# A change to a kernel

A Trainium2 kernel in Tile for eight cores. Each change is traced through the code before it is run; then its result is given, and at the end why.

## The inputs

From the reference program:

~~~python
D_MODEL = 1024
BATCH = 1
SEQ = 512
DEPTH = 2
DEC_BATCH = 1
DEC_SEQ = 512
PAST_LEN = 128
HEAD_DIM = 64
GRID_W = 64
NA_HEADS = 4
NA_WIN_H = 8
NA_WIN_W = 16
SW_HEADS = 4
SW_KV_HEADS = 2
SW_HALF_WINDOW = 128
SW_BLOCK = 128
DIL_PAIRS = ((128, 1), (512, 4), (2048, 16))
DIL_HEADS_PER_GROUP = 2
DIL_HEADS = DIL_HEADS_PER_GROUP * len(DIL_PAIRS)
DIFF_HEADS = 4
DIFF_HALF = HEAD_DIM // 2
DIFF_Q_BLOCK = 128
T5_BUCKETS = 32
T5_MAX_DIST = 128
T5_B0 = 0
T5_C0 = T5_B0 + SW_HEADS
T5_D0 = T5_C0 + DIL_HEADS
T5_HEADS = T5_D0 + DIFF_HEADS
A_W = 3 * NA_HEADS * HEAD_DIM
B_W = (SW_HEADS + 2 * SW_KV_HEADS) * HEAD_DIM
C_W = 3 * DIL_HEADS * HEAD_DIM
D_W = 3 * DIFF_HEADS * HEAD_DIM
PROJ_WIDTH = A_W + B_W + C_W + D_W
SPLIT_POINTS = (A_W, A_W + B_W, A_W + B_W + C_W)
MIX_WIDTH = (NA_HEADS + SW_HEADS + DIL_HEADS + DIFF_HEADS) * HEAD_DIM
D_FF = 2816
RMS_EPS = 1e-6
NEG_INF = -1e30
kernel_name = 'hybrid_parallel_heads_bidir_encoder'
_drawn_inputs = setup_float32
def setup_float32(seed: int = 0) -> dict:
    key = jax.random.key(0)
    ks = jax.random.split(key, 24)
    D = D_MODEL
    def nrm(k, shape, scale):
        return jax.random.normal(k, shape, jnp.float32) * scale
    return {
        'x_prompt': nrm(ks[0], (BATCH, SEQ, D), 1.0),
        'x_sample': nrm(ks[1], (DEC_BATCH, DEC_SEQ, D), 1.0),
        'c_prompt': nrm(ks[2], (BATCH, D), 1.0),
        'c_sample': nrm(ks[3], (DEC_BATCH, D), 1.0),
        'norm_attn_g': 1.0 + nrm(ks[4], (DEPTH, D), 0.05),
        'norm_ffn_g': 1.0 + nrm(ks[5], (DEPTH, D), 0.05),
        'w_ada': nrm(ks[6], (DEPTH, D, 6 * D), 0.5 * D ** -0.5),
        'b_ada': nrm(ks[7], (DEPTH, 6 * D), 0.02),
        'w_in': nrm(ks[8], (DEPTH, D, PROJ_WIDTH), D ** -0.5),
        'qkn_a': 1.0 + nrm(ks[9], (DEPTH, 2, HEAD_DIM), 0.05),
        'qkn_b': 1.0 + nrm(ks[10], (DEPTH, 2, HEAD_DIM), 0.05),
        'qkn_c': 1.0 + nrm(ks[11], (DEPTH, 2, HEAD_DIM), 0.05),
        'qkn_d': 1.0 + nrm(ks[12], (DEPTH, 2, DIFF_HALF), 0.05),
        'rpb_a': nrm(ks[13], (DEPTH, NA_HEADS, 2 * NA_WIN_H - 1, 2 * NA_WIN_W - 1), 0.1),
        'sink_b': nrm(ks[14], (DEPTH, SW_HEADS), 0.5),
        't5_table': nrm(ks[15], (T5_BUCKETS, T5_HEADS), 0.1),
        'lam_d': nrm(ks[16], (DEPTH, 4, DIFF_HALF), 0.1),
        'subln_d': 1.0 + nrm(ks[17], (DEPTH, HEAD_DIM), 0.05),
        'w_out': nrm(ks[18], (DEPTH, MIX_WIDTH, D), MIX_WIDTH ** -0.5),
        'w_up': nrm(ks[19], (DEPTH, D, 2 * D_FF), D ** -0.5),
        'conv_w': nrm(ks[20], (DEPTH, 3, 2 * D_FF), 0.3) + jnp.array([0.0, 1.0, 0.0], jnp.float32)[None, :, None],
        'conv_b': nrm(ks[21], (DEPTH, 2 * D_FF), 0.02),
        'w_down': nrm(ks[22], (DEPTH, D_FF, D), D_FF ** -0.5),
    }
def setup_float32(seed=0):
    import zlib
    import numpy as np
    out = dict(_drawn_inputs(seed))
    spreads = {}
    factors = {'norm_attn_g': 8.0,
     'qkn_a': 8.0,
     'qkn_b': 8.0,
     'qkn_c': 8.0,
     'qkn_d': 8.0,
     'rpb_a': 8.0,
     'sink_b': 8.0,
     't5_table': 8.0,
     'lam_d': 8.0,
     'subln_d': 7.085,
     'conv_b': 6.144}
    for name, (base, spread) in spreads.items():
        noise = np.random.default_rng([zlib.crc32(name.encode()), seed]).standard_normal(out[name].shape)
        drawn = base * np.exp(spread * noise) if base else spread * noise
        out[name] = __import__('jax').numpy.asarray(drawn.astype(out[name].dtype))
    for name, factor in factors.items():
        out[name] = (out[name] * factor).astype(out[name].dtype)
    return out
def setup_inputs():
    return {k: jnp.asarray(v).astype(jnp.bfloat16) for k, v in setup_float32(0).items()}
~~~

## The kernel

This version passes the check below. Parts that the changes do not touch are left out, as marked.

~~~python
import math
import numpy as np
import ml_dtypes
from concourse import bass, mybir
from concourse.libnrt import PhysicalAddress, logical_to_physical_core_id
from concourse.replica_groups import get_dma_mask_from_physical
F32 = mybir.dt.float32
F16 = mybir.dt.float16
I32 = mybir.dt.int32
BF = mybir.dt.bfloat16
ACT = mybir.ActivationFunctionType
ALU = mybir.AluOpType
AX = mybir.AxisListType
NARM = 512
NEG = -1e30
EPS = 1e-6
T5_THRESH = (1, 2, 3, 4, 5, 6, 7, 8, 12, 16, 23, 32, 46, 64, 91)
def input_shard_spec():
    return {}
def t5_bucket(rel):
    n = abs(int(rel))
    b = sum(1 for t in T5_THRESH if n >= t)
    return b + (16 if rel > 0 else 0)
# ... lines 24 to 27 left out
    ps = arm.pa.phys
# ... lines 29 to 38 left out
def consts_np():
# ... lines 40 to 53 left out
    oh = np.zeros((32, 1024), np.float32)
    for i in u:
        oh[t5_bucket(d[i]), i] = 1
# ... lines 57 to 94 left out
    return c
def send(cc, sem, src, slot):
    for arm in cc.tc.SwitchCoreId([mybir.EngineType.Pool], n=NARM):
        j, rt = routes(arm)
        cc.remote_dma_fused([
            bass.RemoteDMATransfer(
                dma_engine_mask=m, srcs=[src(jj)],
                dsts=[bass.Dst(slot(j), rid=pa.rid, pnc=pa.pnc, write_sem=sem.sem)])
            for jj, pa, m in rt])
def collective(tc, outs, sems):
    return tc.collective(replica_groups=[list(range(8))], alternate_barrier_sems=True, shared_outs=outs, sems=sems)
def kernel(tc, ins, outs):
# ... lines 107 to 113 left out
    V, S, G, T = nc.vector, nc.scalar, nc.gpsimd, nc.tensor
    cn = consts_np()
    dr = {k: nc.inline_tensor(np.ascontiguousarray(v), name="k_" + k) for k, v in cn.items()}
    with contextlib.ExitStack() as st:
        sb = st.enter_context(tc.sbuf_pool(name="sb", bufs=1))
        wk = st.enter_context(tc.sbuf_pool(name="wk", bufs=2))
        wk4 = st.enter_context(tc.sbuf_pool(name="wk4", bufs=4))
        pmm = st.enter_context(tc.psum_pool(name="pmm", bufs=4))
        pip = st.enter_context(tc.psum_pool(name="pip", bufs=2))
# ... lines 123 to 125 left out
        def mmt():
            return pmm.tile([128, 512], F32, name="mm")
        def ipt():
            return pip.tile([128, 512], F32, name="ip")
        crow = sb.tile([16, 128], BF, name="crow")
        for s, nm in enumerate(("c_prompt", "c_sample")):
            sy.dma_start(out=crow[8 * s:8 * s + 8, :], in_=ins[nm][0, :].rearrange("(k p) -> k p", p=128))
        ident = sb.tile([128, 128], F32, name="ident")
        S.dma_start(out=ident[:], in_=dr["ident"][:, :])
        grow = sb.tile([32, 128], BF, name="grow")
        S.dma_start(out=grow[0:16, :], in_=ins["norm_attn_g"][:, :].rearrange("l (k p) -> (l k) p", p=128))
        S.dma_start(out=grow[16:32, :], in_=ins["norm_ffn_g"][:, :].rearrange("l (k p) -> (l k) p", p=128))
        bada = sb.tile([1, 2, 768], BF, name="mr")
        wada = [None, None]
        def gated(bi, on):
            if on is not None:
                tc.add_manual_dep(bi.ins, on.ins.name, mybir.DependencyInfo(mybir.DependencyClass.Sync, mybir.DependencyReason.DATA),
                                  reason="the load stays behind the exchange")
        def load_ada(l, on=None):
            wada[l] = sb.tile([128, 8, 768], BF, name="wd")
            for hf in range(2):
                gated(sy.dma_start(out=wada[l][:, 4 * hf:4 * hf + 4, :],
                                   in_=ins["w_ada"][l, 512 * hf:512 * hf + 512, bass.ds(pid * 768, 768)].rearrange("(k p) n -> p k n", p=128)), on)
        xin = sb.tile([128, 2, 1024], BF, name="xn")
        for s, nm in enumerate(("x_prompt", "x_sample")):
            sy.dma_start(out=xin[:, s, :], in_=ins[nm][0, bass.ds(j * 128, 128), :].rearrange("(i c) d -> c i d", c=4))
        flag = sb.tile([128, 2], F32, name="flag")
        sy.dma_start(out=flag[:], in_=dr["flag"][bass.ds(pid, 1), :].broadcast_to([128, 2]))
        hsel = sb.tile([16, 640], BF, name="usAB")
# ... lines 155 to 157 left out
        selc = sb.tile([32, 8], F32, name="selc")
        sy.dma_start(out=selc[:], in_=dr["sel"][bass.ds(pid * 32, 32), :])
        wout = sb.tile([128, 9, 1024], BF, name="wout")
        W = {}
        HEADS = ((j * 64, 256), None, (2432 + j * 64, 256), (1280 + hh * 64, 384), (1408 + hh * 64, 384), (1536 + hh * 64, 384))
        def win_part(l, slots, on=None):
            for (t, h) in slots:
                if h == 1:
                    off = 768 + (j * 64 if t == 0 else 256 + 128 * (t - 1) + kv * 64)
                else:
                    off = HEADS[h][0] + HEADS[h][1] * t
                gated(sy.dma_start(out=W["in"][:, :, 6 * t + h, :],
                                   in_=ins["w_in"][l, :, bass.ds(off, 64)].rearrange("(k p) n -> p k n", p=128)), on)
        def new_win():
            W["in"] = sb.tile([128, 8, 18, 64], BF, name="win")
        def load_wout(l, on=None):
            w = ins["w_out"]
            for h, c0, c1, r in ((0, 0, 3, 0), (1, 0, 3, 256), (0, 1, 4, 896), (1, 1, 4, 512), (0, 2, 5, 640), (1, 2, 5, 768),
                                 (0, 6, 7, 128), (1, 6, 7, 384)):
                gated(sy.dma_start(out=wout[64 * h:64 * h + 64, c0:c1 + 1:c1 - c0, :],
                                   in_=w[l, r:r + 128, :].rearrange("(a p) n -> p a n", p=64)), on)
            gated(sy.dma_start(out=wout[:, 8, :], in_=w[l, 1024:1152, :]), on)
        def load_wup(l, on=None):
            w = ins["w_up"]
            wup = W["up"] = sb.tile([128, 8, 2, 640], BF, name="wup")
            wupm = W["upm"] = sb.tile([128, 8, 2, 64], BF, name="wupm")
            for h in range(2):
                gated(sy.dma_start(out=wup[:, :, h, :],
                                   in_=w[l, :, bass.ds(2816 * h + j * 704, 640)].rearrange("(k p) n -> p k n", p=128)), on)
            for h in range(2):
                gated(sy.dma_start(out=wupm[:, :, h, :],
                                   in_=w[l, :, bass.ds(2816 * h + j * 704 + 640, 64)].rearrange("(k p) n -> p k n", p=128)), on)
        def load_wd(l, on=None):
            w = ins["w_down"]
            wd = W["d"] = sb.tile([128, 6, 1024], BF, name="wd")
            gated(sy.dma_start(out=wd[:, 0:5, :], in_=w[l, bass.ds(704 * j, 640), :].rearrange("(c p) n -> p c n", p=128)), on)
            gated(sy.dma_start(out=wd[0:64, 5, :], in_=w[l, bass.ds(704 * j + 640, 64), :]), on)
        new_win()
        win_part(0, [(0, 2), (0, 3), (1, 2), (1, 3)] + [(2, h) for h in range(6)])
        oh = sb.tile([34, 1024], BF, name="g16")
        tT = sb.tile([16, 34], BF, name="tT")
        G.memset(tT[:], 0.0)
        S.dma_start(out=tT[14:16, :], in_=dr["tt"][:, :])
        S.dma_start(out=tT[0:14, 0:32], in_=ins["t5_table"][:, :].rearrange("b h -> h b"))
        S.dma_start(out=oh[:], in_=dr["oh"][:, :])
        ohc = sb.tile([34, 256], BF, name="ohc")
        S.dma_start(out=ohc[:], in_=dr["ohc"][:, :])
        s0 = sb.tile([128, 3, 3], F16, name="s0")
        b0 = sb.tile([38, 3, 2, 128], F16, name="b0")
        qrow = sb.tile([2, 2, 3, 128], BF, name="usD")
        amask = sb.tile([128, 64], BF, name="amask")
        lamr = sb.tile([128, 2, 4, 32], BF, name="lamr")
        sinkr = sb.tile([128, 2], BF, name="sinkr")
        subr = sb.tile([128, 2, 64], BF, name="subr")
# ... lines 212 to 225 left out
        scra = nc.dram_tensor("scr_a", (2, 128 * 1920), BF)
        biasA = sb.tile([128, 14, 64], BF, name="biasA")
        rpbt = sb.tile([128, 15, 31], BF, name="rr")
        def load_rpb(l):
            sy.dma_start(out=rpbt[:].rearrange("p a b -> p (a b)"),
                         in_=ins["rpb_a"][l, bass.ds(j, 1), :, :].rearrange("o a b -> o (a b)").broadcast_to([128, 465]))
        def build_bias_a(l):
            rr = rpbt
            rp = sb.tile([128, 15, 128], BF, name="rp")
            G.memset(rp[:], 0.0)
            G.tensor_copy(rp[0:64, 0:14, 112:128], rr[0:64, 1:15, 0:16])
            G.tensor_copy(rp[0:64, 1:15, 0:15], rr[0:64, 1:15, 16:31])
            G.tensor_copy(rp[64:128, 0:14, 48:79], rr[64:128, 0:14, :])
            sy.dma_start(out=scra[l, :].rearrange("(p f) -> p f", p=128), in_=rp[:].rearrange("p a b -> p (a b)"))
            for c in range(4):
                o = scra[l, 127 + 1919 * c:128 + 1919 * c]
                sy.dma_start(out=biasA[32 * c:32 * c + 32, :, :],
                             in_=bass.AP(tensor=o.tensor, offset=o.offset, ap=[[4 * 1919, 32], [128, 14], [1, 64]]))
        def mask_bias_a():
            G.tensor_tensor(biasA[:], biasA[:], amask[:].unsqueeze(1).broadcast_to([128, 14, 64]), ALU.add)
        wz = wk4.tile([128, 512], F16, name="P")
        V.memset(wz[:], 0.0)
        def warm(n, src, lhs):
            p = ipt()
            for _ in range(n):
                T.matmul(p[:], lhsT=lhs, rhs=src, start=True, stop=True)
        warm(5, wz[:], wz[:, 0:128])
        ident16 = sb.tile([128, 128], F16, name="ident16")
        V.tensor_copy(ident16[:], ident[:])
        one4 = sb.tile([1, 4], F16, name="one4")
        V.memset(one4[:, 0:2], 1.0)
        V.memset(one4[:, 2:4], 0.0)
        def colform(rows, n):
            r32 = wk.tile([n, 128], F32, name="cf%d" % n)
            V.tensor_copy(r32[:], rows)
            p = mmt()
            T.transpose(p[:, 0:n], r32[:], ident[0:n, 0:n])
            return p
        def rsqrt(y, m, shape, tag, eng=None):
            E = eng or V
            t = wk.tile(shape, F32, name="nt" + tag)
# ... lines 267 to 279 left out
        ct = sb.tile([128, 16], F32, name="ct")
        V.tensor_copy(ct[:], cp[:, 0:16])
        ce = sb.tile([128, 16], F32, name="ce")
# ... lines 283 to 286 left out
        sl = sb.tile([128, 8, 4], F16, name="sl")
# ... lines 288 to 290 left out
        gcol = sb.tile([128, 32], F32, name="gcol")
# ... lines 292 to 294 left out
        x = sb.tile([128, 1024], F32, name="x")
        def build_x():
            for hf in range(2):
                cs = slice(512 * hf, 512 * hf + 512)
                S.activation(x[:, cs], xin[:, 0, cs], ACT.Copy, scale=flag[:, 0:1])
                V.scalar_tensor_tensor(x[:, cs], xin[:, 1, cs], flag[:, 1:2], x[:, cs], ALU.mult, ALU.add)
        mall = [None, None]
        modc = [sb.tile([128, 4, 8], F32, name="modc%d" % l) for l in range(2)]
        gates = [[None, None], [None, None]]
        def ada(l):
            msb = sb.tile([4, 768], F32, name="hs")
# ... lines 306 to 313 left out
            ma = mall[l] = sb.tile([32, 768], F32, name="mall%d" % l)
# ... lines 315 to 318 left out
        def build_mod(l):
# ... lines 320 to 323 left out
            pc = wk.tile([128, 8, 6], F32, name="pc")
            V.tensor_copy(pc[:], p[:, 0:48].rearrange("p (o r) -> p r o", o=6))
            pf = pc[:].rearrange("p r o -> p (r o)")
            for i, m in enumerate((0, 1, 3, 4)):
                if i % 2 == 0:
                    V.tensor_copy(modc[l][:, i, :], pf[:, 8 * m:8 * m + 8])
                else:
                    n = i // 2
                    V.scalar_tensor_tensor(modc[l][:, i, :], pf[:, 8 * m:8 * m + 8], 1.0,
                                           gcol[:, 16 * n + 8 * l:16 * n + 8 * l + 8], ALU.add, ALU.mult)
        def build_gates(l, which=((0, 2), (1, 5))):
            ma = mall[l]
            for n, m in which:
                g = sb.tile([128, 1024], F16, name="gate%d" % n)
                c = 0
                while c < 1024:
                    r, o = divmod(1024 * m + c, 768)
                    w = min(768 - o, 1024 - c, 512)
                    p = mmt()
                    T.matmul(p[:, 0:w], lhsT=selc[:, r:r + 1].broadcast_to([32, 128]), rhs=ma[:, o:o + w], start=True, stop=True)
                    S.copy(g[:, c:c + w], p[:, 0:w])
                    c += w
                gates[l][n] = g
        qcol = sb.tile([128, 3, 2], F32, name="qcol")
        nlam = sb.tile([128, 2], F32, name="nlam")
        subg = sb.tile([128, 2, 64], F32, name="subg")
        sink = sb.tile([128, 2], F32, name="sink")
        nsink = sb.tile([128, 2], F32, name="nsink")
        def small_setup():
            qpr = sb.tile([2, 3, 128], F32, name="usAB")
            V.tensor_tensor(qpr[:], qrow[:, 0], qrow[:, 1], ALU.mult)
            V.tensor_scalar(qpr[:], qpr[:], 0.125, None, ALU.mult)
            V.tensor_scalar(qpr[:, 2, 0:64], qpr[:, 2, 0:64], 8.0 / math.sqrt(32.0), None, ALU.mult)
            p = mmt()
            for t in range(3):
                T.transpose(p[:, 2 * t:2 * t + 2], qpr[:, t, :], ident[0:2, 0:2])
            V.tensor_copy(qcol[:].rearrange("p a b -> p (a b)"), p[:, 0:6])
            lt = sb.tile([128, 2, 2, 32], F32, name="lt")
            lv = lamr[:].rearrange("p l (a b) e -> p l a b e", b=2)
            V.tensor_tensor(lt[:], lv[:, :, :, 0, :], lv[:, :, :, 1, :], ALU.mult)
            ls = sb.tile([128, 2, 2], F32, name="ls")
            V.tensor_reduce(ls[:], lt[:], AX.X, ALU.add)
            S.activation(ls[:], ls[:], ACT.Exp)
            V.tensor_tensor(nlam[:], ls[:, :, 1], ls[:, :, 0], ALU.subtract)
            for l in range(2):
                li = 0.8 - 0.6 * math.exp(-0.3 * l)
                V.tensor_scalar(nlam[:, l:l + 1], nlam[:, l:l + 1], -li, None, ALU.add)
                V.tensor_scalar(subg[:, l, :], subr[:, l, :], 1.0 - li, None, ALU.mult)
            V.tensor_copy(sink[:], sinkr[:])
            V.tensor_scalar(nsink[:], sink[:], -1.0, None, ALU.mult)
        bias = {}
        scr = nc.dram_tensor("scr_t5", (5, 128 * 1024), BF)
        t5b = sb.tile([34, 5, 128], BF, name="usC0")
        def bias_heads():
            for c0, w in ((0, 512), (512, 128)):
                p = ipt()
                T.matmul(p[0:34, 0:w], lhsT=tT[:], rhs=hsel[:, c0:c0 + w], start=True, stop=True)
                S.copy(t5b[:].rearrange("p a b -> p (a b)")[:, c0:c0 + w], p[0:34, 0:w])
        bvec = {}
        BT = ("B", "C0", "D", "C1", "C2")
        def bias_rows(i):
            cls = i >= 3
            if i != 4:
                bvec["v"] = wk.tile([128, 1024], BF, name="praw0" if i < 2 else "praw1")
            o0 = 256 if i == 4 else 0
            vec = bvec[i] = bvec["v"]
            for hf in range(1 if cls else 2):
                p = ipt()
                w = 256 if cls else 512
                T.matmul(p[:, 0:w], lhsT=t5b[:, i, :], rhs=(ohc if cls else oh)[:, w * hf:w * hf + w], start=True, stop=True)
                (V.tensor_copy if (i + hf) % 2 else S.copy)(vec[:, o0 + w * hf:o0 + w * hf + w], p[:, 0:w])
        def bias_write(i, on):
            if i >= 3:
                o0 = 256 * (i - 3)
                gated(sy.dma_start(out=scr[i, 0:128 * 256].rearrange("(p f) -> p f", p=128), in_=bvec[i][:, o0:o0 + 256]), on)
            else:
                gated(sy.dma_start(out=scr[i, :].rearrange("(p f) -> p f", p=128), in_=bvec[i][:]), on)
        for i in range(5):
            bias[BT[i]] = sb.tile([128, 128 if i >= 3 else 896], BF, name="bias" + BT[i])
        def bias_read(i):
            bt = bias[BT[i]]
            if i >= 3:
                sy.dma_start(out=bt[:], in_=scr[i, 127:127 + 128 * 255].rearrange("(p f) -> p f", p=128)[:, 0:128])
            else:
                o = scr[i, 127:128]
                sy.dma_start(out=bt[:], in_=bass.AP(tensor=o.tensor, offset=o.offset, ap=[[1023, 4], [4 * 1023, 32], [1, 896]]))
        ccol = [None, None]
        def load_conv(l):
            cr = sb.tile([44, 128], BF, name="cr")
            for h in range(2):
                o = 2816 * h + j * 704
                sy.dma_start(out=cr[20 * h:20 * h + 15, :],
                             in_=ins["conv_w"][l, :, bass.ds(o, 640)].rearrange("a (c p) -> a c p", p=128))
                sy.dma_start(out=cr[20 * h + 15:20 * h + 20, :],
                             in_=ins["conv_b"][l, bass.ds(o, 640)].rearrange("(c p) -> c p", p=128))
                sy.dma_start(out=cr[40:43, 64 * h:64 * h + 64], in_=ins["conv_w"][l, :, bass.ds(o + 640, 64)])
                sy.dma_start(out=cr[43:44, 64 * h:64 * h + 64],
                             in_=ins["conv_b"][l:l + 1, bass.ds(o + 640, 64)])
            return cr
        def build_conv(l, cr):
            p = colform(cr[:], 44)
            cc_ = sb.tile([128, 44], F32, name="ccol%d" % l)
            V.tensor_copy(cc_[:], p[:, 0:44])
            V.tensor_scalar(cc_[:, 20:40], cc_[:, 20:40], 0.5, None, ALU.mult)
            V.tensor_scalar(cc_[64:128, 40:44], cc_[64:128, 40:44], 0.5, None, ALU.mult)
            ccol[l] = cc_
        ssq = sb.tile([128, 2], F32, name="ssq")
        def square(hf):
            sq = sb.tile([128, 512], BF, name="sqj")
            S.activation(sq[:], x[:, 512 * hf:512 * hf + 512], ACT.Square, scale=1.0 / 32, accum_out=ssq[:, hf:hf + 1])
        def norm_scale():
            m = wk.tile([128, 1], F32, name="nm")
            V.scalar_tensor_tensor(m[:], ssq[:, 0:1], EPS, ssq[:, 1:2], ALU.add, ALU.add)
            r = wk.tile([128, 1], F32, name="nr")
            rsqrt(r[:], m[:], [128, 1], "1")
            xn = sb.tile([128, 1024], F32, name="xn")
            for hf in range(2):
                V.tensor_scalar(xn[:, 512 * hf:512 * hf + 512], x[:, 512 * hf:512 * hf + 512], r[:], None, ALU.mult)
            return xn
        def norm_turn(xn):
            ps = []
            for hf in range(2):
                p = mmt()
                for q in range(4):
                    k = 4 * hf + q
                    T.transpose(p[:, 128 * q:128 * q + 128], xn[:, 128 * k:128 * k + 128], ident[:])
                ps.append(p)
            return ps
        def modulate(l, n, ps, dst, halves=(0, 1)):
            for hh_ in halves:
                for q in range(4):
                    hf = q % 2
                    k = 4 * hh_ + q
                    src = ps[hh_][:, 128 * q:128 * q + 128].rearrange("p (c i) -> p i c", c=4)
                    d = dst[:, k, :].rearrange("p (i c) -> p i c", c=4)
                    sh, sc = modc[l][:, 2 * n, k:k + 1], modc[l][:, 2 * n + 1, k:k + 1]
                    if hf == 0:
                        S.activation(d, src, ACT.Identity, bias=sh, scale=sc)
                    else:
                        V.tensor_scalar(d, src, sc, sh, ALU.mult, ALU.add)
        vsb = sb.tile([128, 4, 4, 64], F16, name="vsb")
        vcl = sb.tile([128, 4, 128], F16, name="vcl")
        PEv, ACTv, DVEv = mybir.EngineType.PE, mybir.EngineType.Activation, mybir.EngineType.DVE
        ACC = {}
        qm = [sb.tile([128, 24], F32, name="qm%d" % i) for i in range(2)]
        qy = [sb.tile([128, 24], F32, name="qy%d" % i) for i in range(2)]
        qyr = [sb.tile([128, 4, 38], F16, name="qyr%d" % i) for i in range(2)]
# ... lines 471 to 473 left out
        def stat(n, w=4):
            if n not in ACC:
                ACC[n] = sb.tile([128, w], F32, name="st_" + n)
            return ACC[n]
        load_rpb(0)
        build_x()
# ... lines 480 to 488 left out
        cr = None
        for l in range(2):
            hs = sb.tile([128, 2, 8, 128], F16, name="hs")
            hr = sb.tile([128, 2, 4, 8, 128], F16, name="hrcv")
            ht = sb.tile([128, 8, 128], F32, name="ht")
            if l:
                xn = norm_scale()
                warm(8, rs[1][:, 3, :], ident16[:])
                ps = norm_turn(xn)
            else:
                ps = ps0
            with collective(tc, [hr[:, 0], hr[:, 1]], 3) as cc:
                for hf in range(2):
                    ks = slice(4 * hf, 4 * hf + 4)
                    modulate(l, 0, ps, hs[:, 0], (hf,))
                    send(cc, cc.sems[hf], lambda jj: hs[:, 0, ks], lambda r: hr[:, 0, r, ks])
                modulate(l, 0, ps, ht)
                for hf in range(2):
                    V.tensor_tensor(hs[:, 1, 4 * hf:4 * hf + 4, :], ht[:, 4 * hf:4 * hf + 4, :],
                                    hs[:, 0, 4 * hf:4 * hf + 4, :], ALU.subtract)
                send(cc, cc.sems[2], lambda jj: hs[:, 1], lambda r: hr[:, 1, r])
                for hf in range(2):
                    cc.wait_inc(cc.sems[hf], 16, acquire=[hr[:, 0, :, 4 * hf:4 * hf + 4]])
                cc.wait_inc(cc.sems[2], 16, acquire=[hr[:, 1]])
            if l == 0:
                bias_rows(1)
                bias_rows(0)
                bias_rows(3)
                bias_rows(4)
                small_setup()
            else:
                build_conv(1, cr)
                build_gates(1, ((1, 5),))
            warm(4, hs[:, 0, 0:4, :], ident16[:])
            vraw = sb.tile([128, 4, 128], F16, name="vraw")
            gate0 = [None]
            def vproj(r):
                p = mmt()
                for k in range(8):
                    T.matmul(p[:, 0:384], lhsT=hr[:, 0, r, k, :], rhs=W["in"][:, k, 12:18, :], start=(k == 0), stop=(k == 7))
                S.copy(vsb[:, r, :, :], p[:, 0:256].rearrange("p (a b) -> p a b", b=64))
                S.copy(vraw[:, r, :], p[:, 256:384])
            def vperm():
                p = mmt()
                for c in range(4):
                    for r in range(4):
                        T.matmul(p[32 * r:32 * r + 32, 128 * c:128 * c + 128], lhsT=ident16[:, c:128:4], rhs=vraw[:, r, :],
                                 start=True, stop=True)
                V.tensor_copy(vcl[:].rearrange("p a b -> p (a b)"), p[:])
            qkh = sb.tile([128, 6, 512], F16, name="g16")
            qkl = sb.tile([128, 6, 512], F16, name="gr")
            acc = {}
            raw = {}
            def proj_items(t):
                def piece(z, hf, k0):
                    def f():
                        if hf == 0 and k0 == 0:
                            acc[z] = ipt()
                        for k in range(k0, k0 + 4):
                            m0 = 6 * z + (0, 4, 2)[t]
                            g0 = T.matmul(acc[z][:], lhsT=W["in"][:, k, m0:m0 + 2, :], rhs=hr[:, hf, :, k, :],
                                          start=(hf == 0 and k == 0), stop=(hf == 1 and k == 7))
                            gate0[0] = gate0[0] or g0
                        if hf == 1 and k0 == 4:
                            sq = wk.tile([128, 512], F16, name="sqk%d" % z)
                            S.activation(sq[:], acc[z][:], ACT.Square, scale=0.125)
                            pr = wk.tile([128, 512], F32, name="praw%d" % z)
                            S.activation(pr[:], acc[z][:], ACT.Copy, scale=qcol[:, t, l:l + 1] if z == 0 else 1.0)
                            raw[(t, z)] = (sq, pr)
                    return f
                return [piece(z, hf, k0) for z in range(2) for hf in range(2) for k0 in (0, 4)]
            def norm_items(t):
                n = 3 if t == 2 else 2
                box = {}
                m, y, yr = qm[t % 2], qy[t % 2], qyr[t % 2]
                def f1():
                    pm = mmt()
                    for z in range(2):
                        for r in range(4):
                            T.matmul(pm[:, 6 * r + 3 * z:6 * r + 3 * z + n], lhsT=raw[(t, z)][0][:, 128 * r:128 * r + 128],
                                     rhs=s0[:, t, 0:n], start=True, stop=True)
                    mv = m[:].rearrange("p (a b) -> p a b", b=3)
                    pv = pm[:, 0:24].rearrange("p (a b) -> p a b", b=3)
                    V.tensor_scalar(mv[:, :, 0:n], pv[:, :, 0:n], EPS, None, ALU.add)
                    E = V if t == 2 else G
                    rsqrt(y[:], m[:], [128, 24], "q", None if t == 2 else G)
                    yv = y[:].rearrange("p (a b) -> p a b", b=6)
                    E.tensor_copy(yr[:, :, 0:6], yv)
                    E.tensor_tensor(yr[:, :, 32:38], yv, yr[:, :, 0:6], ALU.subtract)
                def f2():
                    pt = mmt()
                    pv = pt[:].bitcast(F16)
                    for r in range(4):
                        T.transpose(pv[0:38, 128 * r:128 * r + 128], yr[:, r, :], ident16[:])
                    rr = wk.tile([38, 512], F16, name="rrow")
                    V.tensor_copy(rr[:], pv[0:38, 0:512])
                    box["rr"] = rr
                def views(z):
                    a = raw[(t, z)][1][:]
                    if t == 1:
                        return (lambda h: h.rearrange("p (c u) -> p c u", c=4)), a.rearrange("p (u c) -> p c u", c=4)
                    if z == 0:
                        return (lambda h: h.rearrange("p (b c i) -> p b c i", b=4, c=4)), a.rearrange("p (b i c) -> p b c i", b=4, c=4)
                    return (lambda h: h), a
                def f3():
                    for z in range(2):
                        pb = mmt()
                        T.matmul(pb[:], lhsT=b0[:, t, z, :], rhs=box["rr"][:], start=True, stop=True)
                        pr = raw[(t, z)][1]
                        V.tensor_tensor(pr[:], pr[:], pb[:], ALU.mult)
                        drip()
                        view, src = views(z)
                        S.copy(view(qkh[:, 2 * t + z, :]), src)
                def f4():
                    for z in range(2):
                        view, src = views(z)
                        V.tensor_tensor(view(qkl[:, 2 * t + z, :]), src, view(qkh[:, 2 * t + z, :]), ALU.subtract)
                        drip()
                return [f1, f2, f3, f4]
            micro = []
            def drip(n=2):
                for _ in range(n):
                    if micro:
                        micro.pop(0)()
            ms1 = sb.tile([128, 4, 256], F16, name="ms1")
            ms2 = sb.tile([128, 4, 128], F16, name="ms2")
# ... lines 615 to 621 left out
            NEGS = {"D0": lambda b: junk[:, b:b + 1], "D1": lambda b: junk[:, 4 + b:5 + b], "A": lambda b: junk[:, b:b + 1],
                    "B": lambda b: nB[:, b:b + 1], "C0": lambda b: n3[:, b, 0, 0:1]}
            DENS = {"D0": lambda b: dD[:, 0, b:b + 1], "D1": lambda b: dD[:, 1, b:b + 1], "A": lambda b: dAB[:, b, 0:1],
                    "B": lambda b: dAB[:, b, 1:2], "C0": lambda b: n3[:, b, 0, 1:2]}
            cur = {}
            def score(ps):
                for i in range(3):
                    for (p, a0, a1, tt, q0, kk, ww) in ps:
                        qa = (qkl if i == 1 else qkh)[a0:a1, 2 * tt, q0:q0 + 128]
                        ka = (qkl if i == 2 else qkh)[a0:a1, 2 * tt + 1, kk:kk + ww]
                        T.matmul(p, lhsT=qa, rhs=ka, start=(i == 0), stop=(i == 2))
            def probs(p, bi, init, ng, ds_, P):
                V.tensor_tensor_reduce(p, p, bi, -1.0, init, ALU.add, ALU.min, ng)
                S.activation(P, p, ACT.Exp, bias=ng, scale=-1.0, accum_out=ds_)
                drip()
            def dense_step(maps, ui, last, early=None):
                box = {}
                def f_s():
                    ps = []
                    for (nm, r0, r1, t, b, lo_, hi_, bi, init, u) in maps:
                        w = 128 * (hi_ - lo_)
                        ps.append((mmt()[:, 0:w], r0, r1, t, 128 * b, 128 * lo_, w))
                    score(ps)
                    box["P"] = []
                    for (p, *_, w), (nm, r0, r1, t, b, lo_, hi_, bi, init, u) in zip(ps, maps):
                        P = wk4.tile([128, 512], F16, name="P")
                        probs(p, bi, init, NEGS[nm](b), DENS[nm](b), P[:, 0:w])
                        box["P"].append(P)
                def f_t():
                    pt = ppt.tile([128, 2, 512], F16, name="pt")
                    PT = box["PT"] = wk.tile([128, 2, 512], F16, name="PT")
                    for m, (P, (nm, r0, r1, t, b, lo_, hi_, bi, init, u)) in enumerate(zip(box["P"], maps)):
                        for q in range(hi_ - lo_):
                            T.transpose(pt[:, m, 128 * q:128 * q + 128], P[:, 128 * q:128 * q + 128], ident16[:])
                    ws = [128 * (mp[6] - mp[5]) for mp in maps]
                    if ws[0] == ws[1]:
                        V.tensor_copy(PT[:, :, 0:ws[0]], pt[:, :, 0:ws[0]])
                    else:
                        for m in range(2):
                            V.tensor_copy(PT[:, m, 0:ws[m]], pt[:, m, 0:ws[m]])
                    if early:
                        early()
                    drip()
                def f_p():
                    if ui not in cur:
                        cur[ui] = pu.tile([128, 2, 4, 64], F32, name="u")
                    U = cur[ui]
                    for m, (nm, r0, r1, t, b, lo_, hi_, bi, init, u) in enumerate(maps):
                        vi = {"A": 0, "B": 1, "D0": 2, "D1": 2, "C0": 3}[nm]
                        for q in range(hi_ - lo_):
                            T.matmul(U[:, u, b, :], lhsT=box["PT"][:, m, 128 * q:128 * q + 128], rhs=vsb[:, lo_ + q, vi, :],
                                     start=(q == 0), stop=(q == hi_ - lo_ - 1))
                    if ui == "AB":
                        last(U)
                    elif last:
                        us = cur["us" + ui] = sb.tile([128, 2, 4, 64], F32, name="us" + ui)
                        if ui == "C0":
                            S.copy(us[:, 0], U[:, 0])
                        else:
                            S.copy(us[:], U[:])
                        last()
                return f_s, f_t, f_p
            nd = sb.tile([128, 4, 2, 2], F32, name="nd")
            def class_step(last, mid):
                box = {}
                def f_s():
                    ps = [mmt(), mmt()]
                    box["P"] = Ps = [wk4.tile([128, 512], F16, name="P") for _ in range(2)]
                    for c in range(4):
                        cs = slice(128 * c, 128 * c + 128)
                        score([(ps[m][:, cs], 64 * m, 64 * m + 64, 1, 128 * c, 128 * c, 128) for m in range(2)])
                    mid()
                    for c in range(4):
                        cs = slice(128 * c, 128 * c + 128)
                        for m in range(2):
                            probs(ps[m][:, cs], bias["C%d" % (m + 1)][:], 1e30, nd[:, c, m, 0:1], nd[:, c, m, 1:2], Ps[m][:, cs])
                def f_t():
                    pt = ppt.tile([128, 2, 512], F16, name="pt")
                    PT = box["PT"] = wk.tile([128, 2, 512], F16, name="PT")
                    for m in range(2):
                        for c in range(4):
                            T.transpose(pt[:, m, 128 * c:128 * c + 128], box["P"][m][:, 128 * c:128 * c + 128], ident16[:])
                    V.tensor_copy(PT[:], pt[:])
                def f_p():
                    U = mmt()[:].rearrange("p (m b d) -> p m b d", m=2, b=4)
# ... lines 707 to 720 left out
            uc = sb.tile([128, 2, 4, 64], F32, name="uc")
            full = lambda b: (0, 4)
            band = lambda b: (max(0, b - 1), min(4, b + 2))
            def toep(nm, b, lo_, hi_):
                return bias[nm][:, 384 - 128 * b + 128 * lo_:384 - 128 * b + 128 * hi_]
            def early_d():
                rd = stat("rd", 8)
                micro.append(lambda: V.reciprocal(rd[:], stat("dD", 8)[:]))
                micro.append(lambda: V.tensor_scalar(rd[:, 4:8], rd[:, 4:8], nlam[:, l:l + 1], None, ALU.mult))
# ... lines 730 to 737 left out
                def rest():
                    V.tensor_reduce(sD[:], us[:, 1], AX.X, ALU.add)
                    G.tensor_tensor(us[:, 0], us[:, 0], subg[:, l, :].unsqueeze(1).broadcast_to([128, 4, 64]), ALU.mult)
                    G.tensor_scalar(sD[:], sD[:], 1.0 / 64, EPS, ALU.mult, ALU.add)
                    rsqrt(rD[:], sD[:], [128, 4], "d", G)
                    G.tensor_tensor(ms1[:, :, 0:64], us[:, 0], rD[:].unsqueeze(2).broadcast_to([128, 4, 64]), ALU.mult)
                return rest
            def early_ab(b):
                S.activation(eB[:, b:b + 1], nB[:, b:b + 1], ACT.Exp, bias=sink[:, l:l + 1])
                micro.append(lambda: V.tensor_tensor(dAB[:, b, 1:2], eB[:, b:b + 1], dAB[:, b, 1:2], ALU.add))
                micro.append(lambda: V.reciprocal(rAB[:, b, :], dAB[:, b, :]))
            def fin_ab(b, U):
                micro.append(lambda: V.tensor_tensor(ms2[:, b, :].rearrange("p (m d) -> p m d", m=2), U[:, :, b, :],
                                                     rAB[:, b, :].unsqueeze(2).broadcast_to([128, 2, 64]), ALU.mult))
# ... lines 752 to 766 left out
                def out():
                    G.tensor_tensor(ms1[:, :, 64:128], us[:, 0], wg[:, :, 0].unsqueeze(2).broadcast_to([128, 4, 64]), ALU.mult)
                    for m in range(2):
                        G.tensor_tensor(ms1[:, :, 128 + 64 * m:192 + 64 * m], uc[:, m],
                                        wg[:, :, m + 1].unsqueeze(2).broadcast_to([128, 4, 64]), ALU.mult)
                    send(cc, cc.sems[0], lambda jj: ms1[:, jj, :], lambda r: mr1[:, r, :])
# ... lines 773 to 775 left out
            for b in range(4):
                steps.append(dense_step([
                    ("D%d" % m, 32 * m, 32 * m + 32, 2, b, 0, 4, toep("D", b, 0, 4), 1e30, m) for m in range(2)],
                    "D", (lambda: later.append(fin_d())) if b == 3 else None, early_d if b == 3 else None))
            for bb in (0, 2):
                steps.append(dense_step([
                    ("C0", 64, 128, 2, b, *band(b), toep("C0", b, *band(b)), 1e30, 0) for b in (bb, bb + 1)],
                    "C0", (lambda: None) if bb == 2 else None))
            steps.append(class_step(fin_c, lambda: (ny[1](), ny[2]())))
            for b in range(4):
                lo_, hi_ = band(b)
                steps.append(dense_step([
                    ("A", 0, 64, 0, b, 0, 4, biasA[:, 6 - 2 * b:14 - 2 * b, :].rearrange("p a b -> p (a b)"), 1e30, 0),
                    ("B", 64, 128, 0, b, lo_, hi_, toep("B", b, lo_, hi_), nsink[:, l:l + 1], 1)],
                    "AB", (lambda U, b=b: fin_ab(b, U)), (lambda b=b: early_ab(b))))
            px, pz, py = proj_items(2), proj_items(1), proj_items(0)
            nx, nz, ny = norm_items(2), norm_items(1), norm_items(0)
            mr1 = sb.tile([128, 4, 256], F16, name="mr1")
            mr2 = sb.tile([128, 4, 128], F16, name="mr2")
            for i in (0, 4, 1, 5, 2, 3, 6, 7):
                px[i]()
            if l == 0:
                win_part(0, [(t, h) for h in (4, 5) for t in range(2)], gate0[0])
                for i in (2, 1, 3, 4, 0):
                    bias_write(i, gate0[0])
                win_part(0, [(t, h) for h in (0, 1) for t in range(2)], gate0[0])
                for i in (2, 1, 3, 4, 0):
                    bias_read(i)
                build_bias_a(0)
                load_wout(0, gate0[0])
                load_ada(1, gate0[0])
            load_wup(l, gate0[0])
            vproj(0)
            nx[0]()
            vproj(1)
            vproj(2)
            nx[1]()
            vproj(3)
            pz[0]()
            nx[2]()
            vperm()
            pz[1]()
            nx[3]()
            pz[2]()
            gf = [[lambda: build_gates(0, ((0, 2),))], [lambda: build_gates(0, ((1, 5),))]] if l == 0 else [[], []]
            fills = [[pz[3], pz[4], pz[5], mask_bias_a], [pz[6], pz[7], py[0], nz[0]], [py[1], py[2], py[3]],
                     [nz[1], py[4], py[5], py[6], nz[2]], [py[7], nz[3], ny[0]], [], [ny[3]], *gf]
            n = len(steps)
            with collective(tc, [mr1[:], mr2[:]], 2) as cc:
                for i in range(n + 2):
# ... lines 826 to 831 left out
                    todo, later[:] = later[:], []
                    if 0 <= i - 2 < n:
                        steps[i - 2][2]()
                    if i >= 5:
                        warm(3, qkh[:, 4, :], ident16[:])
                    for f in todo:
                        f()
                drip(99)
                send(cc, cc.sems[1], lambda jj: ms2[:, jj, :], lambda r: mr2[:, r, :])
                for i, m in ((0, mr1), (1, mr2)):
                    cc.wait_inc(cc.sems[i], 16, acquire=[m[:]])
            if l == 0:
                cr = load_conv(0)
            mt = sb.tile([128, 9, 128], F16, name="mt")
            dd = sb.tile([128, 128], F16, name="dd")
            V.tensor_copy(dd[:].rearrange("p (a b) -> p a b", a=2), mr1[:, 2:4, 0:64])
            parts = [[(mr1[:, 0, 0:128], 1), (mr1[:, 0, 128:256], 2), (mr1[:, 1, 0:128], 4), (mr1[:, 1, 128:256], 5), (dd[:], 8)],
                     [(mr2[:, 0, :], 0), (mr2[:, 1, :], 3), (mr2[:, 2, :], 6), (mr2[:, 3, :], 7)]]
            def residual(p, n, hf):
                t = wk.tile([128, 512], F32, name="praw0")
                cs = slice(512 * hf, 512 * hf + 512)
                V.tensor_tensor(t[:], p[:], gates[l][n][:, cs], ALU.mult)
                (V if hf else G).tensor_tensor(x[:, cs], x[:, cs], t[:], ALU.add)
                square(hf)
            po = [mmt(), mmt()]
# ... lines 857 to 869 left out
            hs2 = sb.tile([128, 8, 128], F16, name="hs")
# ... lines 871 to 873 left out
            h2 = sb.tile([128, 4, 8, 128], F16, name="hrcv")
# ... lines 875 to 884 left out
            else:
                prm = sb.tile([128, 128], F32, name="ms1")
                prm16 = sb.tile([128, 128], F16, name="ms2")
# ... lines 888 to 891 left out
            g16 = sb.tile([128, 4, 6, 128], F16, name="g16")
            up0 = [None]
            def up(lhs, ks=range(8), p=None):
                p = p or mmt()
                for k in ks:
                    g0 = T.matmul(p[:], lhsT=lhs(k), rhs=h2[:, :, k, :], start=(k == 0), stop=(k == 7))
                    up0[0] = up0[0] or g0
                return p
            def conv(p, cw, o):
                S.activation(o[:], p[:], ACT.Identity, bias=cw[3], scale=cw[1])
                V.scalar_tensor_tensor(o[:, 1:512], p[:, 0:511], cw[0], o[:, 1:512], ALU.mult, ALU.add)
                V.scalar_tensor_tensor(o[:, 0:511], p[:, 1:512], cw[2], o[:, 0:511], ALU.mult, ALU.add)
            def canon(a):
                return a.rearrange("p (b i c) -> p b c i", b=4, c=4)
            def flat(a):
                return a.rearrange("p (b c i) -> p b c i", b=4, c=4)
            def blk(a):
                return a.rearrange("p (b t) -> p b t", b=4)
# ... lines 910 to 913 left out
            def glu(c, act, fin):
                n = 128 if c < 5 else 64
                uv = wk.tile([128, 512], F32, name="praw0")
                ug = wk.tile([128, 512], F32, name="praw1")
# ... lines 918 to 933 left out
                def act2():
                    th = box["th"] = wk.tile([128, 512], F32, name="PT")
                    S.activation(flat(th[0:n, :]), canon(ug[0:n, :]), ACT.Tanh)
                    pr = box["pr"] = wk.tile([128, 512], F32, name="pr")
                    (V if c == 4 else G).tensor_tensor(flat(pr[0:n, :]), canon(uv[0:n, :]), canon(ug[0:n, :]), ALU.mult)
                def fin2():
                    V.scalar_tensor_tensor(g16[0:n, :, c, :], blk(box["th"][0:n, :]), 1.0, blk(box["pr"][0:n, :]), ALU.add, ALU.mult)
                return act2, fin2
            rs = [sb.tile([128, 4, 512], F16, name=n_) for n_ in ("hs", "xn")]
            rr_ = sb.tile([128, 2, 4, 512], F16, name="rr_")
            if l == 1:
                xb = sb.tile([128, 1024], BF, name="ht")
            def down(hf, b, p, cs):
                for c in cs:
                    kk = 128 if c < 5 else 64
                    T.matmul(p[:], lhsT=g16[0:kk, b, c, :], rhs=W["d"][0:kk, c, 512 * hf:512 * hf + 512],
                             start=(c == 5), stop=(c == 4))
            def shed(hf, b, p):
                if b % 2:
                    S.copy(rs[hf][:, b, :], p[:])
                else:
                    V.tensor_copy(rs[hf][:, b, :], p[:])
            if l == 1:
                xall = sb.tile([128, 2, 8, 512], BF, name="win")
                G.memset(xall[:].bitcast(F32), 0.0)
            with collective(tc, [rr_[:, 0], rr_[:, 1]] + ([xall[:, 0], xall[:, 1]] if l else []), 4 if l else 2) as cc:
# ... lines 960 to 984 left out
                for hf in range(2):
                    cc.wait_inc(cc.sems[hf], 16, acquire=[rr_[:, hf]])
                if l == 0:
                    build_mod(1)
# ... lines 989 to 995 left out
                for hf in range(2):
# ... lines 997 to 1003 left out
                    t = wk.tile([128, 512], F32, name="praw0")
# ... lines 1005 to 1017 left out
        for hf in range(2):
# ... lines 1019 to 1023 left out
~~~

## The check

Each version is built for the chip and then run in the instruction-level simulator with its race detector on. The run must end, and the outputs must be finite and agree with the reference within bounds. A version can fail by a data race, a semaphore race, a deadlock, NaN or inf, wrong values, a read of memory that it has not written, or a refusal by the build. The simulator fills memory that was never written with NaN and refuses most reads of bytes that still belong to an earlier tile. Tile gives a tile its slot at its first write; tiles of one tag take their slots in the order in which the code first writes them, while other ready work may be reordered; a deadlock over slots is found when the kernel is built.

## Change 1, to the kernel above

~~~diff
--- before.py
+++ after.py
@@ -349,15 +349,18 @@
         subg = sb.tile([128, 2, 64], F32, name="subg")
         sink = sb.tile([128, 2], F32, name="sink")
         nsink = sb.tile([128, 2], F32, name="nsink")
-        def small_setup():
+        def setup_q():
             qpr = sb.tile([2, 3, 128], F32, name="usAB")
             V.tensor_tensor(qpr[:], qrow[:, 0], qrow[:, 1], ALU.mult)
             V.tensor_scalar(qpr[:], qpr[:], 0.125, None, ALU.mult)
             V.tensor_scalar(qpr[:, 2, 0:64], qpr[:, 2, 0:64], 8.0 / math.sqrt(32.0), None, ALU.mult)
+            return qpr
+        def setup_qcol(qpr):
             p = mmt()
             for t in range(3):
                 T.transpose(p[:, 2 * t:2 * t + 2], qpr[:, t, :], ident[0:2, 0:2])
             V.tensor_copy(qcol[:].rearrange("p a b -> p (a b)"), p[:, 0:6])
+        def setup_rest():
             lt = sb.tile([128, 2, 2, 32], F32, name="lt")
             lv = lamr[:].rearrange("p l (a b) e -> p l a b e", b=2)
             V.tensor_tensor(lt[:], lv[:, :, :, 0, :], lv[:, :, :, 1, :], ALU.mult)
@@ -441,20 +444,20 @@
                 V.tensor_scalar(xn[:, 512 * hf:512 * hf + 512], x[:, 512 * hf:512 * hf + 512], r[:], None, ALU.mult)
             return xn
         def norm_turn(xn):
-            ps = []
+            ps = [mmt(), mmt()]
             for hf in range(2):
-                p = mmt()
                 for q in range(4):
                     k = 4 * hf + q
-                    T.transpose(p[:, 128 * q:128 * q + 128], xn[:, 128 * k:128 * k + 128], ident[:])
-                ps.append(p)
+                    o = 256 * hf + 128 * (q % 2)
+                    T.transpose(ps[q // 2][:, o:o + 128], xn[:, 128 * k:128 * k + 128], ident[:])
             return ps
         def modulate(l, n, ps, dst, halves=(0, 1)):
             for hh_ in halves:
-                for q in range(4):
-                    hf = q % 2
+                for q in (0, 2, 1, 3):
+                    hf = q // 2
                     k = 4 * hh_ + q
-                    src = ps[hh_][:, 128 * q:128 * q + 128].rearrange("p (c i) -> p i c", c=4)
+                    o = 256 * hh_ + 128 * (q % 2)
+                    src = ps[hf][:, o:o + 128].rearrange("p (c i) -> p i c", c=4)
                     d = dst[:, k, :].rearrange("p (i c) -> p i c", c=4)
                     sh, sc = modc[l][:, 2 * n, k:k + 1], modc[l][:, 2 * n + 1, k:k + 1]
                     if hf == 0:
@@ -511,15 +514,9 @@
                     cc.wait_inc(cc.sems[hf], 16, acquire=[hr[:, 0, :, 4 * hf:4 * hf + 4]])
                 cc.wait_inc(cc.sems[2], 16, acquire=[hr[:, 1]])
             if l == 0:
-                bias_rows(1)
-                bias_rows(0)
-                bias_rows(3)
-                bias_rows(4)
-                small_setup()
-            else:
-                build_conv(1, cr)
-                build_gates(1, ((1, 5),))
-            warm(4, hs[:, 0, 0:4, :], ident16[:])
+                qpr = setup_q()
+                setup_rest()
+            warm(8, hs[:, 0, 0:4, :], ident16[:])
             vraw = sb.tile([128, 4, 128], F16, name="vraw")
             gate0 = [None]
             def vproj(r):
@@ -630,9 +627,13 @@
                         qa = (qkl if i == 1 else qkh)[a0:a1, 2 * tt, q0:q0 + 128]
                         ka = (qkl if i == 2 else qkh)[a0:a1, 2 * tt + 1, kk:kk + ww]
                         T.matmul(p, lhsT=qa, rhs=ka, start=(i == 0), stop=(i == 2))
+            scr4 = sb.tile([128, 4, 512], F32, name="rr_")
+            turn = [0]
             def probs(p, bi, init, ng, ds_, P):
-                V.tensor_tensor_reduce(p, p, bi, -1.0, init, ALU.add, ALU.min, ng)
-                S.activation(P, p, ACT.Exp, bias=ng, scale=-1.0, accum_out=ds_)
+                turn[0] += 1
+                sc = scr4[:, turn[0] % 4, 0:P.shape[1]]
+                V.tensor_tensor_reduce(sc, p, bi, -1.0, init, ALU.add, ALU.min, ng)
+                S.activation(P, sc, ACT.Exp, bias=ng, scale=-1.0, accum_out=ds_)
                 drip()
             def dense_step(maps, ui, last, early=None):
                 box = {}
@@ -792,32 +793,47 @@
             nx, nz, ny = norm_items(2), norm_items(1), norm_items(0)
             mr1 = sb.tile([128, 4, 256], F16, name="mr1")
             mr2 = sb.tile([128, 4, 128], F16, name="mr2")
-            for i in (0, 4, 1, 5, 2, 3, 6, 7):
+            for n, i in enumerate((0, 4, 1, 5, 2, 3, 6, 7)):
                 px[i]()
+                if l == 0 and n == 2:
+                    setup_qcol(qpr)
             if l == 0:
+                bias_write(2, gate0[0])
                 win_part(0, [(t, h) for h in (4, 5) for t in range(2)], gate0[0])
-                for i in (2, 1, 3, 4, 0):
-                    bias_write(i, gate0[0])
+                bias_read(2)
                 win_part(0, [(t, h) for h in (0, 1) for t in range(2)], gate0[0])
-                for i in (2, 1, 3, 4, 0):
+            vproj(0)
+            nx[0]()
+            vproj(1)
+            vproj(2)
+            if l == 0:
+                bias_rows(1)
+            nx[1]()
+            vproj(3)
+            if l == 0:
+                bias_rows(3)
+                bias_rows(4)
+            pz[0]()
+            nx[2]()
+            vperm()
+            pz[1]()
+            if l == 0:
+                bias_rows(0)
+            nx[3]()
+            pz[2]()
+            if l == 0:
+                for i in (1, 3, 4, 0):
+                    bias_write(i, None)
+                for i in (1, 3, 4, 0):
                     bias_read(i)
                 build_bias_a(0)
                 load_wout(0, gate0[0])
                 load_ada(1, gate0[0])
             load_wup(l, gate0[0])
-            vproj(0)
-            nx[0]()
-            vproj(1)
-            vproj(2)
-            nx[1]()
-            vproj(3)
-            pz[0]()
-            nx[2]()
-            vperm()
-            pz[1]()
-            nx[3]()
-            pz[2]()
-            gf = [[lambda: build_gates(0, ((0, 2),))], [lambda: build_gates(0, ((1, 5),))]] if l == 0 else [[], []]
+            if l == 0:
+                gf = [[lambda: build_gates(0, ((0, 2),))], [lambda: build_gates(0, ((1, 5),))]]
+            else:
+                gf = [[lambda: build_gates(1, ((1, 5),))], [lambda: build_conv(1, cr)]]
             fills = [[pz[3], pz[4], pz[5], mask_bias_a], [pz[6], pz[7], py[0], nz[0]], [py[1], py[2], py[3]],
                      [nz[1], py[4], py[5], py[6], nz[2]], [py[7], nz[3], ny[0]], [], [ny[3]], *gf]
             n = len(steps)
@@ -832,7 +848,7 @@
                     todo, later[:] = later[:], []
                     if 0 <= i - 2 < n:
                         steps[i - 2][2]()
-                    if i >= 5:
+                    if 5 <= i < n:
                         warm(3, qkh[:, 4, :], ident16[:])
                     for f in todo:
                         f()
~~~

### Trace

1. Hunks in order.
 - `small_setup` splits into `setup_q` (tile `qpr`, tag `usAB`), `setup_qcol` (one `mm` bank, writes `qcol`) and `setup_rest`.
 - `norm_turn` and `modulate` place the eight transposes differently in two `mm` banks, and ScalarE and VectorE split them by bank.
 - After the first collective, `bias_rows(1/0/3/4)`, `build_conv(1, cr)` and `build_gates(1, ...)` leave; `warm` goes from 4 to 8.
 - `probs` writes to `scr4` (tag `rr_`) instead of in place in PSUM.
 - `setup_qcol` runs inside the `px` loop. `bias_rows`, `bias_write` and `bias_read` are spread among `vproj`, `nx` and `pz`. Layer 1 gets gate and conv fills.
 - The loop's `warm` stops at `i < n`.

2. `qpr` and `qcol`. Tag `usAB` has one slot, held first by `hsel`. `hsel` is read by `bias_heads`, whose call is in left-out lines, but `bias_rows(2)` must follow it because it reads `t5b`, and no printed `bias_rows(2)` follows line 488. `dense_step` makes `us` only for a `ui` other than "AB", so nothing else printed takes the slot.
 `qcol` is written after trip n=2 (pieces 0, 4, 1). Its first reader is piece 3 (z=0, hf=1, k0=4) at n=5, then every later z=0 close. The write is earlier in the code, so the dependency is tracked. Layer 1 reuses the finished `qcol`. The `mm` bank takes three 2-column fp32 transposes and is read by VectorE. Closed.

3. Transpose layout. For hf=0, q=0..3, the targets are ps0@0, ps0@128, ps1@0, ps1@128; for hf=1 they are ps0@256, ps0@384, ps1@256, ps1@384. `modulate` reads k=4·hh_+q from `ps[q // 2]` at 256·hh_+128·(q%2). For k=6, hh_=1 and q=2 give ps1@256, which is what was written. All eight blocks are distinct and fill both banks.
 q=0,1 go to ScalarE on ps0 and q=2,3 to VectorE on ps1. The formula is scale·x+shift on both, so values hold. `hs` and `ht` use the same routine, so the remainder stays consistent. Left-out lines may use `ps`; the printed calls agree.

4. `probs`. `sc` is `[128, w]` fp32 in SBUF, with w=`P.shape[1]`: 512, 384, 256 or 128. `scr4` has four rows of 512. The VectorE op has one PSUM input, `p`, and one SBUF input, `bi`, which fits the one-PSUM-input limit in the Trainium skill's page PSUM — Partial Sum Buffer. The output may be SBUF. ScalarE reads exactly the columns just written.
 Turn 1 uses row 1, turn 4 row 0, turn 5 row 1 again; the row-1 reuse is a write after a read of one tile, which is tracked. Nothing printed reads `p` afterwards.

5. Does `scr4` clash with `rr_`? Sizes are 4·512·4 = 8192 bytes and 2·4·512·2 = 8192 bytes per partition, so the tag does not grow. In layer 0 `scr4` is last read in the steps; `rr_` then becomes a collective's output. Could a peer write while this core still uses `scr4`? The collective takes `rr_` as a shared output of a tile that needs its slot. `h2` takes `hrcv` from `hr` in the same way, after local readers. In layer 1, `scr4` waits for the readers of layer 0's `rr_`, all earlier in the code. No unordered pair shows.

6. Slots of `praw0` (two) in layer 0. First writes in code order: raw(2,0) at `px[3]`; `bias_rows(1)`; `bias_rows(0)`; raw(1,0) at `pz[3]`. The third needs a slot. raw(2,0) is last read in `nx[3]`, which stands after `bias_rows(0)`. The tile of `bias_rows(1)` is last read by `bias_write(1, None)`, also after it. So the third tile waits on later code either way.

7. Tag `g16` (one slot) makes this sharper. `oh` holds it; `bias_rows(0)` reads `oh`. `qkh` has the same tag and is first written in `nx[2]`, before `bias_rows(0)`. So the `S.copy` into `qkh` waits for the last matmul of `bias_rows(0)`, hf=1. That matmul needs an `ip` bank. One bank holds `acc[0]` of `pz[0]` until `pz[3]`; the other holds hf=0 until its `S.copy`, which needs a `praw0` slot.
 Through raw(2,0) there is a ring: `S.copy` for bias 0, then `nx[3]`, then `qkh`, then `oh`, then matmul hf=1, then that `S.copy`. Is there another exit?

8. The exit is the second `praw0` slot. `bias_write(1, None)` needs only the two copies of `bias_rows(1)`, which need `t5b`, `oh` and `ip` banks freed by `px`. Earlier work on the sync queue is `bias_write(2)`, the `win_part` loads gated on the first `px` matmul, and `bias_read(2)`; none waits on `qkh` or on bias 0. It is ready work, so it may be taken past the stuck copies, and slots come from a free pool.
 It frees one `praw0` slot; bias 0's hf=0 copy runs; the bank frees; hf=1 runs; `oh` releases; `qkh` is written; `nx[3]` follows. The ring does not shut, provided the freed slot may be either of the two.

9. Slots of `praw1`: bias 2 (call unseen), raw(2,1), bias 3 and 4 together, raw(1,1). The third needs `bias_write(2, gate0[0])`, gated on a matmul already issued; it stands earlier in the code. `bias_rows(4)` writes columns 256..511 of bias 3's tile, because `bvec["v"]` is still that tile: `bias_rows(0)` comes later. Closed.

10. `ip` order: `acc` for `px` z=0 and z=1, both freed at pieces 3 and 7; bias 1 twice; biases 3 and 4; `acc[0]` of `pz`; bias 0 twice; then `pz[4]`. Each freeing copy stands before the next need, apart from the case in step 8.

11. `t5b` has tag `usC0`. The next user, `us` of the C0 steps, is first written in the collective loop, after `bias_rows(0)`. `usD`, held by `qrow`, is released by `setup_q`.

12. Bias reads against use. `bias_read(2)` fills `bias["D"]`, read from step 0. The reads for 1, 3, 4 and 0 stand before the loop; C0, the class step and B come after the four D steps. Each write to `scr` precedes its read in the code, and each row of `scr` is separate.

13. Layer-1 fills. `build_gates(1, ((1, 5),))` writes `gate1`, whose layer-0 use ended with that layer; its reader is the later FFN residual. `build_conv(1, cr)` is a late-bound lambda; `cr` is reassigned in print only under `l == 0`, so in layer 1 it keeps the object the old call used. `ccol[1]` is wanted in `glu`, after the loop. Both use `mm` banks released by plain copies. The loop lines that call fills are left out; entries 7 and 8 already existed.

14. `5 <= i < n` with n=11 only drops `warm` calls at i=11 and 12. Their outputs are never read.

15. Weighing. The one serious place is the `praw0`/`g16`/`ip` ring, a build deadlock if `bias_write(1, None)` could not be reached; it is independent and ready, which closes it. The riskiest new access is `S.copy` into `qkh` while `oh` is still wanted, closed by `bias_write(i, None)` with i=1. Values, banks and operands hold. The forecast is a pass, with deadlock as the remaining risk.

Verdict before the run: it passes the check (chance of passing: 70 in 100).

### Result

The version deadlocked.

~~~text
concourse.bass_interp.DeadlockException: Deadlock detected!
Tile g16_1953 (needed by I-2119, InstTensorCopy from kernel.py::598) is waiting for a slot of tag 'g16' (without tag= or offset=, a tile's tag is its name) of pool 'sb' (bufs=1); all of that tag's slots are held by g16_153.
Tile ip_2150 (needed by I-2151, InstMatmult from kernel.py::396) is waiting for a slot of tag 'ip' (without tag= or offset=, a tile's tag is its name) of pool 'pip' (bufs=2); all of that tag's slots are held by ip_2111, ip_2147.
If the tiles on a line above must be live at the same time, raise bufs= for their tag or give some of them another tag.
Core 0, ins I-2123, InstTensorCopy from kernel.py::598 deadlocked waiting for instruction I-2119, InstTensorCopy from kernel.py::598 to start in instruction I-2123
Core 0, ins I-2149, InstTensorCopy from kernel.py::397 deadlocked waiting for instruction I-2123, InstTensorCopy from kernel.py::598 to start in instruction I-2149
Core 0, ins I-2152, InstTensorCopy from kernel.py::397 deadlocked waiting for instruction I-2151, InstMatmult from kernel.py::396 to complete in instruction I-2152
Core 0, ins I-2153, InstTensorTensor from kernel.py::602 deadlocked waiting for instruction I-2119, InstTensorCopy from kernel.py::598 to complete in instruction I-2153
Core 0, ins I-2153, InstTensorTensor from kernel.py::602 deadlocked waiting for instruction I-2152, InstTensorCopy from kernel.py::397 to start in instruction I-2153
Core 0, ins I-2154, InstTensorTensor from kernel.py::602 deadlocked waiting for instruction I-2123, InstTensorCopy from kernel.py::598 to complete in instruction I-2154
Core 0, ins I-2154, InstTensorTensor from kernel.py::602 deadlocked waiting for instruction I-2153, InstTensorTensor from kernel.py::602 to start in instruction I-2154
Core 0, ins I-2155, InstMatmult from kernel.py::546 deadlocked waiting for instruction I-2151, InstMatmult from kernel.py::396 to start in instruction I-2155
[cut]
~~~

## Trying a fix

Step 7 saw part of this ring, but closed it through `praw0`; step 8's exit misses ScalarE's queue order. I-2119 and I-2123 are the `S.copy` calls into `qkh` (line 598, `nx[2]`), and I-2119 needs the `g16` slot held by `oh` (g16_153). The last reader of `oh` is I-2151, hf=1 of `bias_rows(0)`. It needs an `ip` bank: ip_2111 is `acc[0]` of `pz[0]`, and ip_2147 is hf=0, freed by the `S.copy` I-2149. That copy waits for I-2123 to start, so no freed `praw0` slot helps. The added `bias_rows(0)` after `nx[2]()` sets this off. The rest is cut. A repair that leaves `oh` and `qkh` in the one slot of `g16` must read `oh` fully before `qkh` is written, without relying on raw(2,0)'s slot, which `nx[3]` frees. Before `pz[0]()`, both `ip` banks also turn over by plain copies; `ht` is idle there.

~~~diff
--- before.py
+++ after.py
@@ -388,5 +388,8 @@
             cls = i >= 3
             if i != 4:
-                bvec["v"] = wk.tile([128, 1024], BF, name="praw0" if i < 2 else "praw1")
+                if i == 0:
+                    bvec["v"] = sb.tile([128, 1024], BF, name="ht")
+                else:
+                    bvec["v"] = wk.tile([128, 1024], BF, name="praw0" if i < 2 else "praw1")
             o0 = 256 if i == 4 else 0
             vec = bvec[i] = bvec["v"]
@@ -814,10 +817,9 @@
                 bias_rows(3)
                 bias_rows(4)
+                bias_rows(0)
             pz[0]()
             nx[2]()
             vperm()
             pz[1]()
-            if l == 0:
-                bias_rows(0)
             nx[3]()
             pz[2]()
~~~

Every reader of `oh` now precedes the first write of `qkh`, and `acc[0]` of `pz` comes after all bias banks. Bias 0 takes 2048 of the 4096 bytes of `ht`, whose earlier readers are the subtractions in the first collective, so space does not grow. Biases 3 and 4 still share their tile. The remaining risk is a second fault hidden by the deadlock, most likely around `scr4` in tag `rr_` or the layer-1 fills in left-out lines. Chance of passing: 80 in 100.

The patched version passed the check.

The run confirms that the deadlock is gone and that no second fault reached the check; the patched version was not run on a chip. It cures the ring by reading `oh` before `qkh` is written. It gives up the change's place for `bias_rows(0)` between `pz[1]` and `nx[3]`. Whether the `ht` hunk is needed is not proven, since no run had the move alone. That "every reader of `oh`" comes first rests for `bias_rows(2)` on left-out lines.

## Why change 1 failed

The deciding rule is that a one-slot tag passes on only after its holder's last reader, and that a copy can be held behind an earlier blocked copy on its own engine, as I-2149 is behind I-2123 here. It comes from the slot rules of the check and from the "to start" waits in the message. In the earlier passing kernel `bias_rows(0)` stood just after the first collective, before any write of `qkh` and before `pz[0]` took an `ip` bank.

On a chip. The build stops while the instructions are being ordered, so no program exists and nothing reaches a chip.

The trace in hindsight. Step 8 went wrong. Step 7 had the right pieces: `qkh` waiting for `oh`, and hf=1 waiting for an `ip` bank that hf=0's `S.copy` must free. It tied that copy to the ring only through its `praw0` slot. Step 8 then freed a `praw0` slot by `bias_write(1, None)` and stated "bias 0's hf=0 copy runs".

It was assumed that this copy could pass the stuck copies into `qkh`. `(V.tensor_copy if (i + hf) % 2 else S.copy)` puts hf=0 on ScalarE, where `S.copy(view(qkh...` stands earlier in the code. The freedom of the sync queue helped a DMA, not this copy.

Step 10 left the `ip` case to step 8, so that case stayed open. With step 8 fall step 15's "which closes it" and its claim that `bias_write(i, None)` with i=1 closes the `S.copy` into `qkh`.

To carry over. When a change moves the last reader of a one-slot tile behind the first write of that tag's next tile, list every engine, tile slot and PSUM bank the reader's chain needs, and, where an engine's order is fixed, as the "to start" waits show here, check that none of its instructions stands on that engine behind that blocked write.
